# A change to a kernel

A Trainium2 kernel in Tile. Each change is traced through the code before it is run; then its result is given, and at the end why.

## The inputs

From the reference program:

~~~python
D_MODEL = 1024
BATCH = 1
SEQ = 512
DEPTH = 2
CHUNK = 64
Q_BLOCK = 128
PLE_DIM = 256
RMS_EPS = 1e-6
SB_HEADS = 8
SB_HEAD_DIM = 64
SB_WIDTH = SB_HEADS * SB_HEAD_DIM
DA_HEADS = 4
DA_HEAD_DIM = 64
DA_V_DIM = 2 * DA_HEAD_DIM
DA_QK_WIDTH = DA_HEADS * 2 * DA_HEAD_DIM
DA_WIDTH = DA_HEADS * DA_V_DIM
ROPE_THETA = 500000.0
ROPE_DIM = DA_HEAD_DIM // 4
N_GROUPS = 4
EXPERTS_PER_GROUP = 8
N_EXPERTS = N_GROUPS * EXPERTS_PER_GROUP
TOP_K = 2
EXPERT_HIDDEN = 256
MOE_BLOCK = 256
IN_SIZES = (SB_WIDTH, SB_WIDTH, SB_WIDTH, DA_QK_WIDTH, DA_QK_WIDTH, DA_WIDTH, D_MODEL, D_MODEL)
IN_WIDTH = sum(IN_SIZES)
IN_OFFSETS = tuple(int(o) for o in np.cumsum(IN_SIZES)[:-1])
DEPTH_2 = 1
EPS = 1e-6
D_FF = 2816
MLA_HEADS = 8
MLA_Q_RANK = 384
MLA_KV_RANK = 256
MLA_NOPE = 64
MLA_ROPE = 32
MLA_V = 64
MLA_THETA = 10000.0
MLA_WIDTH = MLA_HEADS * MLA_V
DIL_HEADS = 8
DIL_HEAD_DIM = 64
DIL_PATTERNS = ((128, 1), (512, 4), (2048, 16))
DIL_WIDTH = DIL_HEADS * DIL_HEAD_DIM
def setup_inputs(seed=0):
    out = dict(first_inputs(seed))
    for name, value in second_inputs(seed + 1).items():
        if name != "x":
            out[name + "_2"] = value
    return out
def setup_inputs(seed=0):
    import zlib
    import numpy as np
    out = dict(_drawn_inputs(seed))
    spreads = {}
    factors = {'b_router_group': 3.806, 'g_ple': 4.359, 'q_norm_g_2': 6.069, 'ffn2_post_g_2': 3.583}
    for name, (base, spread) in spreads.items():
        noise = np.random.default_rng([zlib.crc32(name.encode()), seed]).standard_normal(out[name].shape)
        drawn = base * np.exp(spread * noise) if base else spread * noise
        out[name] = __import__('jax').numpy.asarray(drawn.astype(out[name].dtype))
    for name, factor in factors.items():
        out[name] = (out[name] * factor).astype(out[name].dtype)
    return out
~~~

## The kernel

This version passes the check below. Parts that the changes do not touch are left out, as marked.

~~~python
import math
from contextlib import ExitStack
from itertools import chain
import ml_dtypes
import numpy as np
import concourse.bass as bass
from concourse import mybir
F = mybir.dt.float32
R = mybir.dt.float32r
BF = mybir.dt.bfloat16
I32 = mybir.dt.int32
U32 = mybir.dt.uint32
# ... lines 13 to 15 left out
S = 512
NT = 4
D = 1024
KT = 8
DEPTH = 2
EPS = 1e-6
NE = 32
CAP = 64
ROUNDS = S // CAP
NRAW, NMORE = 3, 5
NSPLIT = 2
# ... lines 27 to 56 left out
    tiles = lambda a: a.reshape(NT, 128, S).transpose(1, 0, 2)
# ... lines 58 to 60 left out
def layouts(i):
# ... lines 62 to 67 left out
    vec, at = [], {}
    def col(name, v):
        c = _cols(v)
        at[name] = (sum(x.shape[1] for x in vec), c.shape[1])
# ... lines 72 to 85 left out
    wi, br, wo, pg, pw, wr, ex = [], [], [], [], [], [], []
    two = lambda t: t.reshape(-1, 2, 128, t.shape[2]).transpose(0, 2, 1, 3).reshape(-1, 128, 2 * t.shape[2])
    for l in range(DEPTH):
# ... lines 89 to 97 left out
        wi.append(two(t[o1]))
        a, b = _stat(i["w_br_a"][l], 4), _stat(i["w_br_b"][l], 4)
        br.append(two(_pair(a, b)))
        for dst, n in ((wo, "w_o"), (pg, "w_ple_gate")):
            t = _stat(i[n][l], KT)
            dst.append(two(t))
        pw.append(_stat(i["w_ple"][l], 2).transpose(1, 0, 2).reshape(128, 2048))
        wr.append(_mov(np.concatenate([i["w_router_group"][l], i["w_router_expert"][l]], axis=1), KT))
        gu = np.concatenate([i["w_exp_gate"][l].reshape(NE, KT, 128, 256), i["w_exp_up"][l].reshape(NE, KT, 128, 256)],
                            axis=3).transpose(0, 2, 1, 3).reshape(NE, 128, 4096)
        dn = i["w_exp_down"][l].reshape(NE, 2, 128, 1024).transpose(0, 2, 1, 3).reshape(NE, 128, 2048)
        ex.append(np.concatenate([gu, dn], axis=2).reshape(NE, 128, 3, 2048).transpose(0, 2, 1, 3))
    o["w_in"], o["w_br"] = f(np.stack(wi)), f(np.stack(br))
    o["w_o"], o["w_pg"], o["w_pw"], o["w_rt"], o["w_ex"] = (f(np.stack(v)) for v in (wo, pg, pw, wr, ex))
# ... lines 112 to 118 left out
    sw = np.concatenate([kr[:, 16:32], kr[:, 0:16]], axis=1)
    t = np.concatenate([ckv, kr, sw, np.zeros((D, 64), w.dtype), cq], axis=1)
# ... lines 121 to 126 left out
    uq = np.concatenate([uq, uq[:, :, 80:96], uq[:, :, 64:80]], axis=2).reshape(384, 1024)
    o["m_uq"] = f(_stat(uq, 3).reshape(2, 4, 128, 384).transpose(0, 2, 1, 3).reshape(2, 128, 1536))
    o["m_ukv"] = f(np.concatenate([_stat(i[n + "_2"][0], 2).transpose(1, 0, 2).reshape(128, 1024) for n in ("w_uk", "w_uv")],
                                  axis=1))
# ... lines 131 to 135 left out
def weave(*parts):
    live = [[g, n, 0] for g, n in parts]
    while live:
        w = min(live, key=lambda w: (w[2] + 0.5) / w[1])
        w[2] += 1
        if next(w[0], live) is live:
            live.remove(w)
class Pool:
    def __init__(self, pool, bufs):
        self.pool, self.bufs = pool, bufs
# ... lines 146 to 164 stand in the diff
        self.t += 1
        if square:
            self.square(t, x)
    def square(self, t, x):
        b, nc = self.b, self.b.nc
        if t == 0:
            self.sum = b.kp.tile([128, S], F, tag="ssq", name=b.name("ssq"), bufs=1)
            nc.scalar.activation(self.sum, x, AF.Square)
        else:
            sq = b.kp.tile([128, S], F, tag="ta", name=b.name("sq"), bufs=2)
            nc.scalar.activation(sq, x, AF.Square)
            if t == KT - 1:
                self.sums = [self.sum, sq]
            else:
                nc.vector.tensor_add(self.sum, self.sum, sq)
    def rstd(self):
        return self.b.rstd(self.sums, D)
class Store:
    def __init__(self, b, out):
        self.b, self.out, self.t = b, out, 0
    def square(self, t, x):
        pass
    def tile(self, x, square=True, quick=False):
        self.b.nc.sync.dma_start(self.out[:, self.t], x)
        self.t += 1
class Build:
    def __init__(self, tc, I, at, taps=None):
        self.tc, self.nc, self.I, self.at, self.taps = tc, tc.nc, I, at, taps
        self.ctx = ExitStack()
        self.uid = 0
        self.cp = self.ctx.enter_context(tc.tile_pool(name="const", bufs=1))
        self.pp = self.ctx.enter_context(tc.tile_pool(name="psum", bufs=1, space=bass.MemoryType.PSUM))
        self.used = [0] * 8
        self.banks(acc=2, s=3, t=3)
        self.dp = self.ctx.enter_context(tc.tile_pool(name="dram", bufs=1, space=bass.MemoryType.DRAM))
        self.xp = self.ctx.enter_context(tc.tile_pool(name="acts", bufs=1))
        self.wp = self.ctx.enter_context(tc.tile_pool(name="weights", bufs=1))
        self.kp = self.ctx.enter_context(tc.tile_pool(name="work", bufs=1))
        self.more, self.turn = None, 0
        self.wide = False
        self.first, self.pieces = None, {}
        self.set_users, self.set_load = [], None
    def name(self, s):
        self.uid += 1
        return f"{s}_{self.uid}"
    def table(self, which):
# ... lines 211 to 213 left out
        if self.set_load is not None and not self.set_users:
# ... lines 215 to 228 left out
    def pool(self, ctx, name, side="left", **bufs):
        return Pool(ctx.enter_context(self.tc.tile_pool(name=self.name(name), bufs=1, side=side, reuse_waits="tile")), bufs)
    def xtile(self, name="x"):
        return self.xp.tile([128, S], F, tag="x", name=self.name(name), bufs=KT)
    def pair(self, name="xs"):
        return (self.xp.tile([128, S], R, tag="xh", name=self.name(name + "h"), bufs=KT),
                self.xp.tile([128, S], R, tag="xl", name=self.name(name + "l"), bufs=KT))
# ... lines 236 to 242 left out
    def ps(self, tag):
        bank = min(self.rings[tag], key=lambda i: self.used[i])
        self.used[bank] = max(self.used) + 1
        return self.pp.tile([128, 512], F, tag=f"bank{bank}", name=self.name(tag), bufs=1)
    def load(self, ap, ring=None):
        if self.first is not None:
            t, self.first = self.first, None
            return t
        if ring is None and self.more is not None:
            self.turn = (self.turn + 1) % (NRAW + NMORE)
        if ring == "more" or (ring is None and self.more is not None and self.turn >= NRAW):
            t = self.more.tile([128, 2048], F, tag="more", name=self.name("more"), bufs=NMORE)
        else:
            t = self.wp.tile([128, 2048], F, tag="raw", name=self.name("raw"), bufs=NRAW)
# ... lines 257 to 259 left out
    def split(self, raw, c0, n, lo_eng=None):
        hi = self.wp.tile([128, 1024], R, tag="whi", name=self.name("whi"), bufs=NSPLIT)
        lo = self.wp.tile([128, 1024], R, tag="wlo", name=self.name("wlo"), bufs=NSPLIT)
        src = raw[:, c0:c0 + n]
        self.nc.scalar.copy(hi[:, :n], src)
        (lo_eng or self.nc.vector).tensor_sub(lo[:, :n], src, hi[:, :n].bitcast(F))
        return hi, lo
    def split512(self, t):
        return [w[:, :512] for w in self.split(t, 0, 512)]
    def parts(self, src, hi, lo, hi_eng=None, lo_eng=None):
        if (hi_eng or self.nc.scalar) is self.nc.scalar:
            self.nc.scalar.copy(hi, src)
        else:
            hi_eng.tensor_copy(hi, src)
        (lo_eng or self.nc.vector).tensor_sub(lo, src, hi.bitcast(F))
    def mm3(self, out, wh, wl, xh, xl, first, last):
        mm = self.nc.tensor.matmul
        mm(out, wh, xh, start=first, stop=False)
        mm(out, wh, xl, start=False, stop=False)
        mm(out, wl, xh, start=False, stop=last)
    def constants(self):
        nc, cp = self.nc, self.cp
        T = lambda shape, dt, name: cp.tile(shape, dt, name=name)
        def ld(name, dt=F, once=False):
            ap = self.I[name]
            t = T(list(ap.shape), dt, "in_" + name) if not once else self.kp.tile([128, 512], F, tag="ta", name=name, bufs=2)
            t = t[:, :ap.shape[1]]
            (nc.scalar if name == "vec" else nc.sync).dma_start(t, ap)
            return t
        self.vec = ld("vec")
        k = ld("k32")
        self.ident, self.swap, self.fold, self.slots = k[:, 0:128], k[:, 128:256], k[:, 256:320], k[:, 320:320 + CAP]
        kb = ld("kbf", BF)
        self.identb, self.notbefore, self.later = kb[:, 0:128], kb[:, 128:256], kb[:, 256:384]
        self.cst, self.brt = ld("cst"), ld("brt")
        tri = ld("tri", once=True)
# ... lines 296 to 303 stand in the diff
        nc.gpsimd.tensor_copy(self.onesr, self.ones)
        nc.gpsimd.tensor_scalar(self.negones, self.ones, -1.0, None, op0=ALU.mult)
        self.lam, self.tabs = [], {}
    def lambdas(self):
        nc = self.nc
        lam = self.kp.tile([128, 512], F, tag="ta", name="lam", bufs=2)
        nc.sync.dma_start(lam, self.I["lam"])
        for l in range(DEPTH):
# ... lines 312 to 315 left out
            nc.vector.tensor_reduce(sm, pr, axis=AX.X, op=ALU.add)
# ... lines 317 to 320 left out
            nc.vector.tensor_scalar(lm[:, 1:2], lm[:, 0:1], init, -1.0, op0=ALU.add, op1=ALU.mult)
            self.lam.append(lm[:, 1:2])
    def angles(self, name, pos, inv, sign, rows, tile):
        nc = self.nc
        ang, ps = tile(F), tile(I32)
        nc.sync.dma_start(ps, self.I[pos])
        nc.vector.tensor_copy(ang, ps)
        col = lambda c: self.cst[:, c:c + 1]
        nc.vector.tensor_scalar(ang, ang, col(inv), None, op0=ALU.mult)
        co, si = tile(F), ps.bitcast(F)
        self.trig(ang, co, si, tile(F), tile(F))
        nc.vector.tensor_scalar(si, si, col(sign), None, op0=ALU.mult)
        if rows is not None:
            nc.vector.tensor_scalar(co, co, col(rows), col(rows + 1), op0=ALU.mult, op1=ALU.add)
# ... lines 335 to 342 left out
    def trig(self, ang, co, si, k, r):
# ... lines 344 to 346 left out
        nc.vector.tensor_scalar(k, k, magic, None, op0=ALU.add)
        nc.vector.tensor_scalar(k, k, -magic, None, op0=ALU.add)
        c1 = 6.28125
        c2 = float(np.float32(np.round((2 * math.pi - c1) * 2.0 ** 21) / 2.0 ** 21))
        c3 = float(np.float32(2 * math.pi - c1 - c2))
        nc.vector.scalar_tensor_tensor(r, k, -c1, ang, op0=ALU.mult, op1=ALU.add)
# ... lines 353 to 371 left out
        V = nc.vector
# ... lines 373 to 379 left out
        V.scalar_tensor_tensor(y, a, 5.0, y, op0=ALU.add, op1=ALU.mult)
# ... lines 381 to 397 left out
        nc.scalar.activation(out, pb, AF.Copy, scale=scale)
        return out
    def dense(self, acc, raw, c0, kt, xs, k0=0, first=True, last=True):
        done = 0
        while done < kt:
            n = min(kt - done, 8)
            wh, wl = self.pieces.pop((id(raw), c0), None) or self.split(raw, c0 + done * 128, n * 128)
            for j in range(n):
                k = done + j
                xh, xl = xs[k0 + k]
                s = slice(j * 128, (j + 1) * 128)
                self.mm3(acc, wh[:, s], wl[:, s], xh, xl, first and k == 0, last and k == kt - 1)
            done += n
# ... lines 411 to 418 left out
        raw = pool.tile([128, 512], F, tag="tsp", name=self.name("raw2"), bufs=2)
# ... lines 420 to 434 left out
    def roped(self, acc, scale, rb, tab, pool, tag):
        nc = self.nc
        T = lambda t: pool.tile([128, 512], F, tag=t, name=self.name(t), bufs=3)
        f, c = T("tsp"), T("ta")
        nc.vector.scalar_tensor_tensor(f, acc, scale, rb, op0=ALU.mult, op1=ALU.mult)
# ... lines 440 to 445 left out
    def both(self, f, pool, tag):
        hi = pool.tile([128, 512], R, tag=tag + "h", name=self.name(tag + "h"), bufs=4)
        lo = pool.tile([128, 512], R, tag=tag + "l", name=self.name(tag + "l"), bufs=4)
        self.parts(f, hi, lo, lo_eng=self.nc.gpsimd)
        return hi, lo
    def sticks(self, q, k, vs, m, pool, y):
        nc = self.nc
        mm = nc.tensor.matmul
# ... lines 454 to 456 left out
        rows = [slice(64 * h, 64 * h + 64) for h in heads]
        sps = {}
        for kts in ((3, 2), (1,), (0,)):
# ... lines 460 to 472 left out
            for h, z in enumerate(zs):
                ta = pool.tile([128, 512], F, tag="ta", name=self.name("ta"), bufs=2)[:, :w]
# ... lines 475 to 500 left out
    def differential(self, q, k, vs, lam, gs, pool, y):
        nc = self.nc
        mm = nc.tensor.matmul
        (qh, ql), (kh, kl) = q, k
        at = [pool.tile([128, 512], F, tag="u", name=self.name("at"), bufs=12) for _ in range(NT)]
# ... lines 506 to 520 left out
            st = pool.tile([128, 3, len(qts), 2], F, tag=f"dst{len(qts)}", name=self.name("dst"), bufs=2)
            es = []
            for j, s in enumerate(ss):
                e = pool.tile([128, 512], F, tag="ta", name=self.name("ta"), bufs=2)
# ... lines 525 to 547 left out
        of = pool.tile([128, 512], F, tag="tw", name=self.name("tw"), bufs=2)
        nc.scalar.copy(of, o)
        sq = pool.tile([128, 512], F, tag="ta", name=self.name("ta"), bufs=2)
# ... lines 551 to 553 left out
        nc.vector.scalar_tensor_tensor(y, of, gs, rb, op0=ALU.mult, op1=ALU.mult)
    def merge(self, ya, yb, back, pool, gates, branches, tile_of, rb, bias=None):
# ... lines 556 to 559 left out
        for src in (ya, yb):
            for m in range(4):
                hi = yp.tile([128, S], R, tag="yh", name=self.name("yh"), bufs=8)
                lo = yp.tile([128, S], R, tag="yl", name=self.name("yl"), bufs=8)
# ... lines 564 to 571 left out
        for m in range(KT):
# ... lines 573 to 584 left out
            hi = pool.tile([128, S], R, tag="mgh", name=self.name("mgh"), bufs=KT)
            lo = pool.tile([128, S], R, tag="mgl", name=self.name("mgl"), bufs=KT)
# ... lines 587 to 590 left out
    def mixer1(self, l, pre, back):
        nc, tc = self.nc, self.tc
        with ExitStack() as c0:
          with ExitStack() as c:
            pool = self.pool(c, "mix", ta=3, tsp=3, tw=3, **{f"sp{i}{k}": 2 for i in "hl" for k in range(3)})
            W = self.I["w_in"][l]
            xs = pre.xs
# ... lines 598 to 604 left out
            def values(c0, vs):
                vs += [U() for _ in range(NT)]
                for m in range(4):
# ... lines 608 to 610 left out
                    for t in range(NT):
                        nc.scalar.activation(vs[t][:, m * 128:(m + 1) * 128], pt[:, t * 128:(t + 1) * 128], AF.Copy,
                                             scale=r[:, t:t + 1])
# ... lines 614 to 627 left out
            def queries(m):
                raw = self.load(W[2 + m])
                qk = qks[m] = []
                for i, sc in enumerate((0.125, 1.0)):
# ... lines 632 to 634 left out
                    qk.append(self.both(f, pool, "qk"))
# ... lines 636 to 639 left out
                raw = self.load(W[6 + m])
                qk = qk2s[m] = []
                for i, sc in enumerate((0.125, 1.0)):
                    qk.append(self.roped(tile_of(raw, i), sc, rb, tab, pool, "rk"))
# ... lines 644 to 646 left out
            for m in range(4):
                ms = slice(m * 128, (m + 1) * 128)
                parts = [(self.sticks(*qks[m], va, m, pool, ya[m]), 3)]
                parts.append((self.differential(*qk2s[m], [v[:, ms] for v in vb], self.lam[l], gs, pool, yb[m]), 3))
                if m < 3:
                    parts.append((queries(m + 1), 4))
                weave(*parts)
          self.banks(acc=2, s=3, t=3)
          with ExitStack() as c:
            pool = self.pool(c, "br")
            x, merged = self.merge(ya, yb, back, pool, lambda m: self.load(W[12 + m]), lambda m: self.load(self.I["w_br"][l, m]),
                                   tile_of, rb)
            nxt = self.before_experts(l)
            for m in range(KT):
                if m % 2 == 0:
                    raw = self.load(self.I["w_o"][l, m // 2])
                acc = self.acc()
                self.dense(acc, raw, (m % 2) * 1024, KT, merged)
                nc.vector.tensor_add(x[m], acc, x[m])
                nxt.tile(x[m])
            self.wide = False
        return x, nxt
    def before_experts(self, l):
        nc = self.nc
        V = nc.vector
        self.ct, self.ce = ExitStack(), ExitStack()
        tok = self.pool(self.ct, "tok", "right")
        early = self.pool(self.ce, "early", "right")
        B = lambda shape, dt, tag, bufs=1: early.tile(shape, dt, tag=tag, name=self.name(tag), bufs=bufs)
        wf = B([128, KT, 36], F, "wf")
        nc.sync.dma_start(wf.rearrange("p k n -> p (k n)"), self.I["w_rt"][l])
        wr = B([128, KT, 128], R, "wr")
        nc.gpsimd.memset(wr.bitcast(F), 0.0)
        V.tensor_copy(wr[:, :, 0:36], wf)
        V.tensor_sub(wr[:, :, 36:72], wf, wr[:, :, 0:36].bitcast(F))
        fold36 = B([128, 36], F, "fold36")
# ... lines 683 to 689 stand in the diff
            self.turn = NRAW - 1
            with ExitStack() as c2:
                gates, rows = self.experts(l, pre, c2)
            emb = self.embed(l, c)
            pre = Ahead(self, f"g_ple{l}")
            self.combine(x, gates, rows, pre)
            self.ple(l, x, emb, pre, nxt)
            self.more = None
        return x
    def experts(self, l, pre, c):
        nc, tc = self.nc, self.tc
        mm = nc.tensor.matmul
        V = nc.vector
        W = self.I["w_ex"]
        pool = self.pool(c, "plan")
        P = lambda shape, dt, tag, bufs=1: pool.tile(shape, dt, tag=tag, name=self.name(tag), bufs=bufs)
        gates = self.kp.tile([128, 2, NT], F, tag="gates", name=self.name("gates"), bufs=1)
        wr, fold36 = self.router
        xs = pre.xs
        with ExitStack() as c2:
            ET = mybir.EngineType
            c2.enter_context(tc.manual_schedule(engines={ET.PE, ET.Activation}))
            late = self.pool(c2, "late")
            T = lambda shape, dt, tag, bufs=1: late.tile(shape, dt, tag=tag, name=self.name(tag), bufs=bufs)
            ahead = [self.load(W[l, i // 3, i % 3], "more" if i < NMORE else "raw") for i in range(NMORE + NRAW)]
            pl = self.ps("acc")
            def router(k):
# ... lines 717 to 731 stand in the diff
            lf = T([128, S], F, "lf")
            nc.scalar.copy(lf, pl)
# ... lines 734 to 741 stand in the diff
            V.tensor_tensor(L, L, self.brt[:, None, l * 36:(l + 1) * 36].to_broadcast([128, NT, 36]), op=ALU.add)
            G, E = L[:, :, 0:4], L[:, :, 4:36]
            ramp = T([128, 36], F, "ramp")
            nc.gpsimd.iota(ramp[:, 0:4], pattern=[[-1, 4]], base=4, channel_multiplier=0, allow_small_or_imprecise_dtypes=True)
            nc.gpsimd.iota(ramp[:, 4:36], pattern=[[-1, 32]], base=32, channel_multiplier=0,
                           allow_small_or_imprecise_dtypes=True)
            st = T([128, 8, NT], F, "st")
            cur = lambda a, n: a[:, :, None].to_broadcast([128, NT, n])
            row = lambda a: a[:, None, :].to_broadcast([128, NT, a.shape[-1]])
            def first(src, n, ra, mx, tag):
                V.tensor_reduce(mx, src, axis=AX.X, op=ALU.max)
                o = T([128, NT, n], F, tag)
                V.tensor_tensor(o, src, cur(mx, n), op=ALU.is_equal)
                V.tensor_mul(o, o, row(ra))
                V.tensor_reduce(st[:, 7], o, axis=AX.X, op=ALU.max)
# ... lines 757 to 760 left out
            V.tensor_scalar(sg, sg, -NEGBIG, NEGBIG, op0=ALU.mult, op1=ALU.add)
            em = T([128, NT, 32], F, "em")
            V.tensor_tensor(em.rearrange("p t (g e) -> p t g e", g=4), E.rearrange("p t (g e) -> p t g e", g=4),
                            sg[:, :, :, None].to_broadcast([128, NT, 4, 8]), op=ALU.add)
            s1 = first(em, 32, ramp[:, 4:36], st[:, 2], "s1")
            em2 = T([128, NT, 32], F, "em2")
            V.scalar_tensor_tensor(em2, s1, 3 * NEGBIG, em, op0=ALU.mult, op1=ALU.add)
            s2 = first(em2, 32, ramp[:, 4:36], st[:, 3], "s2")
            ar = T([128, NT, 32], R, "ar")
            V.tensor_add(ar, s1, s2)
            a = ar.bitcast(F)
            pr = self.ps("t")
            flat = lambda v: v.rearrange("p t e -> p (t e)")
            mm(pr[:, 0:128], self.before, flat(ar), start=True, stop=False, skip_group_check=True)
            for j in range(NT - 1):
                n = NT - 1 - j
                mm(pr[:, (j + 1) * 32:128].rearrange("p (t e) -> p t e", e=32), self.onesr,
                   ar[:, j:j + 1, :].to_broadcast([128, n, 32]), start=False, stop=False, skip_group_check=True)
            for j in range(NT):
                mm(pr[:, 128:160], self.onesr, ar[:, j], start=False, stop=(j == NT - 1), skip_group_check=True)
            rank = P([128, NT, 32], F, "rank")
            V.scalar_tensor_tensor(flat(rank), pr[:, 0:128], 1.0, flat(a), op0=ALU.add, op1=ALU.mult)
            most = P([128, 1], F, "most")
            V.tensor_reduce(most, pr[:, 128:160], axis=AX.X, op=ALU.max)
            over = P([128, 1], I32, "over")
            V.tensor_copy(over, most)
            base = T([128, NT], F, "base")
            nc.gpsimd.iota(base, pattern=[[-256, NT]], base=4096, channel_multiplier=-2, allow_small_or_imprecise_dtypes=True)
            V.tensor_tensor(em, a, cur(base, 32), op=ALU.mult)
            dest = P([128, NT, 32], R, "dest")
            V.tensor_sub(dest, em, s2)
            ge = T([128, NT, 4], F, "ge")
            V.tensor_tensor(ge, G, cur(st[:, 0], 4), op=ALU.subtract)
            self.act(ge, ge, AF.Exp)
            V.tensor_reduce(st[:, 1], ge, axis=AX.X, op=ALU.add)
            V.tensor_sub(st[:, 4], st[:, 3], st[:, 2])
            self.act(st[:, 4], st[:, 4], AF.Exp)
            V.scalar_tensor_tensor(st[:, 5], st[:, 4], 1.0, st[:, 1], op0=ALU.add, op1=ALU.mult)
            V.reciprocal(gates[:, 0], st[:, 5])
            V.tensor_mul(gates[:, 1], gates[:, 0], st[:, 4])
            rr = P([128, NT, 2], R, "rr")
            V.tensor_copy(rr[:, :, 0], r)
            V.tensor_sub(rr[:, :, 1], r, rr[:, :, 0].bitcast(F))
        self.ce.close()
        rows = self.dp.tile([2 * S, D], F, name=self.name("rows"))
# ... lines 806 to 821 stand in the diff
                    pg = self.ps("t")
                    ks = slice(k * 128, (k + 1) * 128)
                    for i, hx in enumerate(self.rows):
                        for t in range(NT):
                            mm(pg[:, i * w:(i + 1) * w], hx[:, t, ks], oh[:, t].rearrange("p e s -> p (e s)"),
                               start=(i == 0 and t == 0), stop=(i == 1 and t == NT - 1), skip_group_check=True)
                    src = pg[:, 0:2 * w].rearrange("p (i e s) -> p e i s", i=2, e=n)
                    dst = xe[k].rearrange("p e (i s) -> p e i s", i=2)
                    if k % 2:
                        V.tensor_copy(dst, src)
                    else:
                        nc.scalar.copy(dst, src)
                    if k == 0:
                        pr = self.ps("t")
                        for i in range(2):
                            for t in range(NT):
                                mm(pr[:, 0:n * CAP], rr[:, t, i:i + 1].to_broadcast([128, 128]), oh[:, t].rearrange("p e s -> p (e s)"),
                                   start=(i + t == 0), stop=(i == 1 and t == NT - 1))
                        nc.scalar.copy(rs.rearrange("p e s -> p (e s)"), pr[:, 0:n * CAP])
                    yield
            return oh, xe, rs, steps()
        def hidden(xe, weights, out):
            acc = self.ps("acc")
            for k in range(KT):
                wh, wl = weights(k)
                mm(acc, xe(k), wh, start=(k == 0), stop=False)
                mm(acc, xe(k), wl, start=False, stop=(k == KT - 1))
                if k % 2:
                    yield
            gu = P([128, 512], F, "gu", 2)
            nc.scalar.copy(gu, acc)
            out.append(gu)
        def result(gu, rs, weights, y, act):
            pf = self.ps("t")
            for j in range(4):
                mm(pf[:, j * CAP:(j + 1) * CAP], gu[:, j * 128:(j + 1) * 128], self.fold, start=True, stop=True)
            hid = P([128, 4, CAP], F, "hid", 2)
            V.tensor_tensor(hid, pf[:, 0:4 * CAP].rearrange("p (j s) -> p j s", j=4), rs[:, None, :].to_broadcast([128, 4, CAP]),
                            op=ALU.mult)
            act(hid[:, 0:2], hid[:, 0:2], AF.Silu)
            V.tensor_mul(hid[:, 0:2], hid[:, 0:2], hid[:, 2:4])
            yield
            ps = self.ps("s")
            for j in range(2):
                ws = [weights(j, i) for i in range(2)]
                for i in range(2):
                    mm(ps[i * CAP:(i + 1) * CAP], hid[:, j], ws[i], start=(j == 0), stop=(j == 1), skip_group_check=True)
            yield
            nc.scalar.copy(y[:, 0:512], ps[0:CAP])
            V.tensor_copy(y[:, 512:1024], ps[CAP:2 * CAP])
        def places(oh, i, col, n):
            pi = self.ps("t")
            for t in range(NT):
                mm(pi[:, 0:2], oh[:, t, i:i + 2].rearrange("p e s -> p (e s)"), col(t), start=(t == 0), stop=(t == NT - 1))
            idx = P([128, 1], I32, "idx", 3)
            for j in range(n):
                ss = slice(j * CAP, (j + 1) * CAP)
                V.tensor_scalar(idx[ss], pi[ss, j:j + 1], -1.0, 4096.0, op0=ALU.mult, op1=ALU.add)
            return idx
        def scatter(y, idx):
            n = y.shape[0]
            s = nc.gpsimd.indirect_dma_start(out=rows, out_offset=bass.IndirectOffsetOnAxis(ap=idx[0:n, :1], axis=0),
                                             in_=y, in_offset=None, bounds_check=2 * S - 1, oob_is_err=False)
# ... lines 885 to 892 stand in the diff
        raws, parts = {}, {}
        def split(e, n):
            if n % 2 == 0:
                raws[e, n // 2] = chunk(e, n // 2)
                if n == 2:
                    raws[e, 2] = chunk(e, 2)
            parts[e, n] = self.split(raws[e, n // 2], n % 2 * 1024, 1024)
        with tc.manual_schedule(engines={ET.PE, ET.Activation, ET.DVE}):
            out, back = [], iter(())
# ... lines 902 to 912 stand in the diff
                    y = P([128, D], F, "y", 2)
                front = hidden(lambda k: xe[k][:, i], lambda k: [w[:, k % 2 * 512:k % 2 * 512 + 512] for w in parts[e, k // 2]], out)
                split(e, 2)
                next(front)
                next(front)
                step()
                split(e, 3)
                for _ in back:
                    pass
                if done and e % 2 == 0:
                    scatter(*done)
                next(front)
                if e + 1 < NE:
                    split(e + 1, 0)
                for _ in front:
                    pass
                if e + 1 < NE:
                    split(e + 1, 1)
                step()
                back = result(out.pop(), rs[:, i], lambda j, i, e=e: raws[e, 2][:, j * 1024 + i * 512:j * 1024 + i * 512 + 512],
                              y[i % 2 * CAP:i % 2 * CAP + CAP], self.act)
                next(back)
# ... lines 935 to 970 stand in the diff
        nc = self.nc
        mm = nc.tensor.matmul
        with ExitStack() as c:
            pool = self.pool(c, "comb")
            dg = pool.tile([128, NT, 2, 128], F, tag="dgg", name=self.name("dgg"))
            for t in range(NT):
                for i in range(2):
                    nc.vector.tensor_scalar(dg[:, t, i], self.ident, gates[:, i, t:t + 1], None, op0=ALU.mult)
            for t in range(NT):
                yt = pool.tile([128, 2, D], F, tag="yt", name=self.name("yt"), bufs=3)
                nc.sync.dma_start(yt, rows[t * 256:(t + 1) * 256].rearrange("(p k) d -> p k d", k=2))
                for half in range(2):
                    pt = self.ps("s")
                    for j in range(4):
                        k = half * 4 + j
                        for i in range(2):
                            mm(pt[:, j * 128:(j + 1) * 128], yt[:, i, k * 128:(k + 1) * 128], dg[:, t, i],
# ... lines 988 to 991 left out
                    if t == NT - 1:
                        for j in range(4):
                            nxt.tile(x[half * 4 + j])
    def kept(self):
        return self.dp.tile([128, KT, S], F, name=self.name("back"))
    def sigmoid_of(self, acc, rb, pool, bias=None):
        g = pool.tile([128, S], F, tag="tg", name=self.name("tg"), bufs=4)
        self.nc.vector.tensor_mul(g, acc, rb)
        if bias is None:
            self.act(g, g, AF.Sigmoid)
# ... lines 1002 to 1023 stand in the diff
        self.ahead = [self.load(self.I["w_pg"][l, m]) for m in range(4)]
        return emb
    def ple(self, l, x, emb, pre, nxt):
        nc = self.nc
        with ExitStack() as c:
            pool = self.pool(c, "ple")
            rb = self.spread(pre.rstd())
            self.table("sigmoid_and_others")
            self.wide = True
            for m in range(KT):
                acc = self.acc()
                self.dense(acc, self.ahead[m // 2], (m % 2) * 1024, KT, pre.xs)
                g = self.sigmoid_of(acc, rb, pool)
                nc.vector.tensor_mul(g, g, emb[m])
                nc.vector.tensor_add(x[m], x[m], g)
                nxt.tile(x[m])
            self.wide = False
    def final_norm(self, x, pre, nxt):
        rb = self.spread(pre.rstd())
        g = self.g("g_final")
        for t in range(KT):
            self.nc.vector.scalar_tensor_tensor(x[t], x[t], g[:, t:t + 1], rb, op0=ALU.mult, op1=ALU.mult)
            nxt.tile(x[t])
    def post_norm(self, x, f, pre, gname, half, nxt):
        nc = self.nc
        rb = self.spread(pre.rstd(), scale=0.5 if half else 1.0)
        g = self.g(gname)
        for t in range(KT):
            nc.vector.scalar_tensor_tensor(f[t], f[t], g[:, t:t + 1], rb, op0=ALU.mult, op1=ALU.mult)
            (nc.gpsimd if t % 2 == 0 and t else nc.vector).tensor_add(x[t], x[t], f[t])
            nxt.tile(x[t], False, t < 2)
        for t in range(KT):
            nxt.square(t, x[t])
    def ffn(self, x, n, pre, nxt):
        nc = self.nc
        V = nc.vector
        NH = 22
        with ExitStack() as c:
            pool = self.pool(c, "ffn")
            xs = pre.xs
            rb = self.spread(pre.rstd())
# ... lines 1065 to 1067 left out
            for m in range(NH):
                raw = self.load(self.I[n + "_gu"][m])
                ag, au = self.acc(), self.acc()
                if m == 0:
                    self.both_dense((ag, au), raw, xs)
# ... lines 1073 to 1075 left out
                a = self.kp.tile([128, S], F, tag="ta", name=self.name("a"), bufs=2)
# ... lines 1077 to 1080 left out
                hi = pool.tile([128, S], R, tag="hh", name=self.name("hh"), bufs=NH)
                lo = pool.tile([128, S], R, tag="hl", name=self.name("hl"), bufs=NH)
# ... lines 1083 to 1099 left out
    def softmax_pair(self, q, k, rows, vs, m, scale, pool, y, cnt=None, neg=None):
        nc = self.nc
        V = nc.vector
        mm = nc.tensor.matmul
        T = lambda shape, tag, bufs: pool.tile(shape, F, tag=tag, name=self.name(tag), bufs=bufs)
# ... lines 1105 to 1146 left out
    def mixer2(self, pre, back, nxt):
        nc, tc = self.nc, self.tc
        V = nc.vector
        with ExitStack() as c0:
          xs = pre.xs
          with ExitStack() as c:
# ... lines 1153 to 1156 left out
            T = lambda shape, dt, tag, bufs: pool.tile(shape, dt, tag=tag, name=self.name(tag), bufs=bufs)
            M = lambda shape, dt, tag, bufs: mla.tile(shape, dt, tag=tag, name=self.name(tag), bufs=bufs)
# ... lines 1159 to 1167 left out
            for m in range(6):
# ... lines 1169 to 1176 left out
                if m != 2:
# ... lines 1178 to 1187 left out
                    hi, lo = (M([128, S], R, "cs", 6) if m > 2 else self.xp.tile([128, S], R, tag="x", name=self.name("cs"), bufs=KT)
# ... lines 1189 to 1210 left out
            def store(pt, rc, vst, m):
                for t in range(NT):
                    dst, src = vst[t][:, m * 128:(m + 1) * 128], pt[:, t * 128:(t + 1) * 128]
# ... lines 1214 to 1225 left out
            def split96(f, A=T):
                hi, lo = A([128, S], R, "qkh", 4), A([128, S], R, "qkl", 4)
# ... lines 1228 to 1261 left out
            M = lambda shape, dt, tag, bufs: dil.tile(shape, dt, tag=tag, name=self.name(tag), bufs=bufs)
# ... lines 1263 to 1288 left out
            for m in range(4):
                parts = [heads2(m)]
# ... lines 1291 to 1311 left out
def program(tc, I, O, at, taps=None, stop=None):
    b = Build(tc, I, at, taps)
    nc = tc.nc
    with b.ctx:
# ... lines 1316 to 1325 left out
        back = I["xT"]
        def begin(pre):
            for t in range(KT):
                pre.tile(x[t], False)
# ... lines 1330 to 1332 left out
        def second(x, pre):
            back = b.kept()
            nxt = Ahead(b, "mix_pre_g", back)
            b.ffn(x, "ffn1", pre, nxt)
            pre = Ahead(b, "ffn2_pre_g")
            x = b.mixer2(nxt, back, pre)
            b.ffn(x, "ffn2", pre, Store(b, O["out"]))
        if stop is None:
            pre = begin(Ahead(b, "g_mix0"))
            for l in range(DEPTH):
                x, pre = b.mixer1(l, pre, back)
                back = b.kept() if l + 1 < DEPTH else None
                nxt = Ahead(b, f"g_mix{l + 1}", back) if l + 1 < DEPTH else Ahead(b)
                b.moe(l, x, pre, nxt)
                pre = nxt
            nxt = Ahead(b, "ffn1_pre_g")
            b.final_norm(x, pre, nxt)
            second(x, nxt)
        elif stop == "mix":
            x, _ = b.mixer1(0, begin(Ahead(b, "g_mix0")), back)
# ... lines 1353 to 1360 left out
def kernel(**inputs):
# ... lines 1362 to 1364 left out
    lay, at = layouts({k: np.asarray(v) for k, v in inputs.items()})
    nc = bacc.Bacc("TRN2", target_bir_lowering=False, num_devices=1)
    I = {k: nc.dram_tensor(f"in_{k}_dram", v.shape, mybir.dt.from_np(v.dtype), kind="ExternalInput").ap()
# ... lines 1368 to 1374 left out
~~~

## The check

Each version is built for the chip and then run in the instruction-level simulator with its race detector on. The run must end, and the outputs must be finite and agree with the reference within bounds. A version can fail by a data race, a semaphore race, a deadlock, NaN or inf, wrong values, a read of memory that it has not written, or a refusal by the build. The simulator fills memory that was never written with NaN and refuses most reads of bytes that still belong to an earlier tile. Tile gives a tile its slot at its first write; tiles of one tag take their slots in the order in which the code first writes them, while other ready work may be reordered; a deadlock over slots is found when the kernel is built.

## Change 1, to the kernel above

~~~diff
--- before.py
+++ after.py
@@ -146,19 +146,25 @@
     def tile(self, shape, dt, tag, name, bufs=1):
         return self.pool.tile(shape, dt, tag=tag, name=name, bufs=self.bufs.get(tag, bufs))
 class Ahead:
-    def __init__(self, b, gain=None, back=None):
-        self.b, self.gain, self.back = b, gain, back
-        self.xs, self.t = [], 0
+    def __init__(self, b, gain=None, back=None, keep=None):
+        self.b, self.gain, self.back, self.keep = b, gain, back, keep
+        self.xs, self.xg, self.t = [], [], 0
     def tile(self, x, square=True, quick=False):
         b, nc, t = self.b, self.b.nc, self.t
         if self.gain is not None:
             g = b.g(self.gain)[:, t:t + 1]
             hi, lo = b.pair()
-            if quick:
-                nc.vector.tensor_scalar(hi, x, g, None, op0=ALU.mult)
+            if self.keep is not None:
+                f = self.keep.tile([128, S], F, tag="xg", name=b.name("xg"), bufs=KT)
+                nc.vector.tensor_scalar(f, x, g, None, op0=ALU.mult)
+                b.parts(f, hi, lo)
+                self.xg.append(f)
             else:
-                nc.scalar.activation(hi, x, AF.Copy, scale=g)
-            nc.vector.scalar_tensor_tensor(lo, x, g, hi.bitcast(F), op0=ALU.mult, op1=ALU.subtract)
+                if quick:
+                    nc.vector.tensor_scalar(hi, x, g, None, op0=ALU.mult)
+                else:
+                    nc.scalar.activation(hi, x, AF.Copy, scale=g)
+                nc.vector.scalar_tensor_tensor(lo, x, g, hi.bitcast(F), op0=ALU.mult, op1=ALU.subtract)
             self.xs.append((hi, lo))
         if self.back is not None:
             nc.sync.dma_start(self.back[:, t], x)
@@ -296,8 +302,6 @@
         self.ones = T([128, 128], F, "ones")
         nc.gpsimd.memset(self.ones, 1.0)
         self.negtri, self.before = T([128, 128], R, "negtri"), T([128, 128], R, "before")
-        self.identr = T([128, 128], R, "identr")
-        nc.gpsimd.tensor_copy(self.identr, self.ident)
         self.negones, self.onesr = T([128, 128], R, "negones"), T([128, 128], R, "onesr")
         nc.gpsimd.tensor_copy(self.negtri, tri[:, 0:128])
         nc.gpsimd.tensor_copy(self.before, tri[:, 128:256])
@@ -683,7 +687,7 @@
         V.tensor_add(fold36, self.ident[:, 0:36], self.ident[:, 36:72])
         self.router = wr, fold36
         self.rows = [tok.tile([128, NT, D], R, tag=tag, name=self.name(tag)) for tag in ("hth", "htl")]
-        return Ahead(self, f"g_ffn{l}")
+        return Ahead(self, f"g_ffn{l}", keep=early)
     def moe(self, l, x, pre, nxt):
         with ExitStack() as c:
             self.more = self.pool(c, "more")
@@ -717,15 +721,14 @@
                 mm(pl, wr[:, k], xs[k][0], start=(k == 0), stop=False)
                 mm(pl, wr[:, k], xs[k][1], start=False, stop=(k == KT - 1))
             def to_rows(k):
-                for part, dst in zip(xs[k], self.rows):
-                    pk = self.ps("s")
-                    for t in range(NT):
-                        ts = slice(t * 128, (t + 1) * 128)
-                        mm(pk[:, ts], part[:, ts], self.identr, start=True, stop=True)
-                    nc.scalar.copy(dst[:, :, k * 128:(k + 1) * 128], pk.rearrange("p (t f) -> p t f", f=128))
+                pk = self.ps("s")
+                for t in range(NT):
+                    ts = slice(t * 128, (t + 1) * 128)
+                    nc.tensor.transpose(pk[:, ts], pre.xg[k][:, ts], self.ident)
+                self.parts(pk.rearrange("p (t f) -> p t f", f=128), *(w[:, :, k * 128:(k + 1) * 128] for w in self.rows))
             for k in range(KT - 1):
                 router(k)
-            for k in range(2):
+            for k in range(KT - 1):
                 to_rows(k)
             r = pre.rstd()
             router(KT - 1)
@@ -734,8 +737,7 @@
             pt = self.ps("t")
             for t in range(NT):
                 mm(pt[:, t * 36:(t + 1) * 36], lf[0:72, t * 128:(t + 1) * 128], fold36[0:72], start=True, stop=True)
-            for k in range(2, KT):
-                to_rows(k)
+            to_rows(KT - 1)
             L = T([128, NT, 36], F, "L")
             V.tensor_tensor(L, pt[:, 0:NT * 36].rearrange("p (t e) -> p t e", t=NT), r[:, :, None].to_broadcast([128, NT, 36]),
                             op=ALU.mult)
@@ -806,16 +808,17 @@
         ep = self.pool(c, "exp")
         P = lambda shape, dt, tag, bufs=1: ep.tile(shape, dt, tag=tag, name=self.name(tag), bufs=bufs)
         self.table("silu_and_others")
+        GR = 4
         scat = []
         tags = ["xh", "xl"]
         def gather(n, rk):
-            oh = P([128, NT, n, CAP], R, "oh", 2)
+            oh = P([128, NT, GR, CAP], R, "oh", 2)[:, :, :n]
             for t in range(NT):
                 V.tensor_tensor(oh[:, t], self.slots[:, None, :].to_broadcast([128, n, CAP]),
                                 rk[:, t, :, None].to_broadcast([128, n, CAP]), op=ALU.is_equal)
             tags.reverse()
-            xe = [self.xp.tile([128, n, 128], R, tag=tags[0], name=self.name("xe"), bufs=KT) for k in range(KT)]
-            rs = P([128, n, CAP], F, "rs", 2)
+            xe = [self.xp.tile([128, GR, 128], R, tag=tags[0], name=self.name("xe"), bufs=KT)[:, :n] for k in range(KT)]
+            rs = P([128, GR, CAP], F, "rs", 2)[:, :n]
             def steps():
                 w = n * CAP
                 for k in range(KT):
@@ -885,8 +888,39 @@
             for o in scat:
                 tc.declare_no_dep(s.ins, o.ins, reason="each slot has a row of its own")
             scat.append(s)
-        GR = 4
-        nxt = gather(GR, rank[:, :, 0:GR])
+        groups = [range(0, 2)] + [range(e, min(e + GR, NE)) for e in range(2, NE, GR)]
+        take = lambda g: gather(len(g), rank[:, :, g.start:g.stop])
+        v = nc.values_load(over[0:1, 0:1], min_val=0, max_val=S)
+        with tc.If(v > CAP):
+            rk2 = P([128, NT, NE], F, "rk2")
+            rc, dc = P([128, NT, 2], F, "rc"), P([128, NT, 2], R, "dc")
+            nc.gpsimd.memset(rc, -1.0)
+            V.tensor_copy(rk2, rank)
+            with tc.For_i(1, ROUNDS, 1) as rnd:
+                V.tensor_scalar(rk2, rk2, float(-CAP), None, op0=ALU.add)
+                with tc.If(v > rnd * CAP):
+                    with tc.For_i(0, NE, 1) as e:
+                        V.tensor_copy(rc[:, :, 0:1], rk2[:, :, bass.ds(e, 1)])
+                        V.tensor_copy(dc, dest[:, :, bass.ds(e, 1)].bitcast(F).to_broadcast([128, NT, 2]))
+                        oh, xe, rs, steps = gather(2, rc)
+                        for _ in steps:
+                            pass
+                        idx = places(oh, 0, lambda t: dc[:, t], 1)
+                        y = P([128, D], F, "y", 2)
+                        def piece(q, i):
+                            t = self.kp.tile([128, S], F, tag="ta", name=self.name("piece"), bufs=2)
+                            nc.sync.dma_start(t, W[l, bass.ds(e, 1), q, :, i * 512:i * 512 + 512].rearrange("o p n -> (o p) n"))
+                            return t
+                        out = []
+                        for _ in hidden(lambda k: xe[k][:, 0], lambda k: self.split512(piece(k // 4, k % 4)), out):
+                            pass
+                        for _ in result(out[0], rs[:, 0], lambda j, i: piece(2, 2 * j + i), y[0:CAP],
+                                        nc.scalar.activation):
+                            pass
+                        nc.gpsimd.indirect_dma_start(
+                            out=rows, out_offset=bass.IndirectOffsetOnAxis(ap=idx[0:CAP, :1], axis=0),
+                            in_=y[0:CAP], in_offset=None, bounds_check=2 * S - 1, oob_is_err=False)
+        nxt = take(groups[0])
         for _ in nxt[3]:
             pass
         chunk = lambda e, q: ahead.pop(0) if ahead else self.load(W[l, e, q])
@@ -902,11 +936,17 @@
             split(0, 0)
             split(0, 1)
             for e in range(NE):
-                i = e % GR
+                g = next(g for g in groups if e in g)
+                i = e - g.start
                 if i == 0:
                     oh, xe, rs, _ = nxt
-                    nxt = gather(GR, rank[:, :, e + GR:e + 2 * GR]) if e + GR < NE else None
-                step = lambda: nxt and next(nxt[3])
+                    n = groups.index(g) + 1
+                    nxt = take(groups[n]) if n < len(groups) else None
+                    if nxt is None:
+                        self.embedding(l, tags[1])
+                def step():
+                    for _ in range(KT // len(g) // 2 if nxt else 0):
+                        next(nxt[3])
                 if e % 2 == 0:
                     done = (y, idx) if e else None
                     idx = places(oh, i, lambda t: dest[:, t, e:e + 2], 2)
@@ -935,36 +975,6 @@
             for _ in back:
                 pass
             scatter(y, idx)
-        v = nc.values_load(over[0:1, 0:1], min_val=0, max_val=S)
-        with tc.If(v > CAP):
-            rk2 = P([128, NT, NE], F, "rk2")
-            rc, dc = P([128, NT, 2], F, "rc"), P([128, NT, 2], R, "dc")
-            nc.gpsimd.memset(rc, -1.0)
-            V.tensor_copy(rk2, rank)
-            with tc.For_i(1, ROUNDS, 1) as rnd:
-                V.tensor_scalar(rk2, rk2, float(-CAP), None, op0=ALU.add)
-                with tc.If(v > rnd * CAP):
-                    with tc.For_i(0, NE, 1) as e:
-                        V.tensor_copy(rc[:, :, 0:1], rk2[:, :, bass.ds(e, 1)])
-                        V.tensor_copy(dc, dest[:, :, bass.ds(e, 1)].bitcast(F).to_broadcast([128, NT, 2]))
-                        oh, xe, rs, steps = gather(2, rc)
-                        for _ in steps:
-                            pass
-                        idx = places(oh, 0, lambda t: dc[:, t], 1)
-                        y = P([128, D], F, "y", 2)
-                        def piece(q, i):
-                            t = self.xp.tile([128, S], F, tag=tags[1], name=self.name("piece"), bufs=KT)
-                            nc.sync.dma_start(t, W[l, bass.ds(e, 1), q, :, i * 512:i * 512 + 512].rearrange("o p n -> (o p) n"))
-                            return t
-                        out = []
-                        for _ in hidden(lambda k: xe[k][:, 0], lambda k: self.split512(piece(k // 4, k % 4)), out):
-                            pass
-                        for _ in result(out[0], rs[:, 0], lambda j, i: piece(2, 2 * j + i), y[0:CAP],
-                                        nc.scalar.activation):
-                            pass
-                        nc.gpsimd.indirect_dma_start(
-                            out=rows, out_offset=bass.IndirectOffsetOnAxis(ap=idx[0:CAP, :1], axis=0),
-                            in_=y[0:CAP], in_offset=None, bounds_check=2 * S - 1, oob_is_err=False)
         self.ct.close()
         return gates, rows
     def combine(self, x, gates, rows, nxt):
@@ -1002,22 +1012,22 @@
         else:
             self.act(g, g, AF.Sigmoid, bias=bias)
         return g
+    def embedding(self, l, tag):
+        T = lambda dt: self.xp.tile([128, S], dt, tag=tag, name=self.name("pe"), bufs=KT)
+        self.emb = []
+        for t in range(2):
+            f, hi, lo = T(F), T(R), T(R)
+            self.nc.sync.dma_start(f, self.I["pT"][l, :, t])
+            self.parts(f, hi, lo)
+            self.emb.append((hi, lo))
     def embed(self, l, c):
         nc = self.nc
-        pool = self.pool(c, "emb")
+        pool = self.pool(c, "emb", "right")
         pw = self.load(self.I["w_pw"][l])
-        ps = []
-        for t in range(2):
-            pf = pool.tile([128, S], F, tag="pf", name=self.name("pf"), bufs=2)
-            nc.sync.dma_start(pf, self.I["pT"][l, :, t])
-            hi = pool.tile([128, S], R, tag="ph", name=self.name("ph"), bufs=2)
-            lo = pool.tile([128, S], R, tag="pl", name=self.name("pl"), bufs=2)
-            self.parts(pf, hi, lo)
-            ps.append((hi, lo))
         emb = []
         for m in range(KT):
             acc = self.acc()
-            self.dense(acc, pw, m * 256, 2, ps)
+            self.dense(acc, pw, m * 256, 2, self.emb)
             e = pool.tile([128, S], F, tag="emb", name=self.name("emb"), bufs=KT)
             nc.scalar.copy(e, acc)
             emb.append(e)
~~~

### Trace

1. The hunks, in order.
- `Ahead` gains `keep`, `xg`; a kept tile is `f` [128,512] F, tag `xg`, 8 bufs in pool `early`.
- `identr` is removed from the constants.
- `before_experts` returns `Ahead(..., keep=early)`.
- `to_rows` becomes four fp32 transposes into one `s` bank, then `parts` into `hth`/`htl`; seven calls now precede `rstd`, one follows.
- `gather` allocates `oh`, `xe`, `rs` at GR=4 and slices to n.
- The overflow `tc.If` block moves ahead of the main loop; `piece` goes to `kp` tag `ta`.
- Groups become sizes 2,4,...,4,2; `step` is rewritten; `embedding` is called in the last group.
- `embed` uses `self.emb` and a right-side pool.

2. Kept tiles. `f` is written by `nc.vector.tensor_scalar(f, x, g, ...)`, then `b.parts(f, hi, lo)` makes `hi` on ScalarE and `lo` on VectorE. `xg` has 8 buffers and t runs 0 to 7, so no slot recurs. Does `early` still live when `to_rows(7)` reads `pre.xg[7]`? `self.ce.close()` stands after the `late` block, so it does.

3. The transposes. `nc.tensor.transpose(pk[:, ts], pre.xg[k][:, ts], self.ident)` has F data, F identity, F output: four 128-column pieces fill 512 fp32, one bank. `self.ident` is a slice of the loaded `k32`. Nothing accumulates over them, so the flag clearing within the bank that the Trainium skill's PSUM page describes costs no data. The evacuation then runs `scalar.copy(hi, src)` and `tensor_sub(lo, src, hi)`. Two engines read one bank, and that page counts even read against read as a collision; here the subtraction takes `hi` as an input, so it follows the copy. Only one of its inputs is in PSUM, as VectorE requires.

4. Could the manual order of PE and Activation lock there? For k=0,1,2 the three `s` banks are taken; k=3 waits on copy and subtraction of k=0. That copy stands earlier on Activation than anything dependent on k=3, and DVE is unpinned in that block. k=6 repeats this. `to_rows(7)` needs xg[7], produced in the mixer before `experts`. No cycle.

5. `identr`: the printed uses were all in the old `to_rows`. Whether a left-out line names it cannot be seen.

6. Space. The `late` phase now holds early = 1152 + 4096 + 160 + 16384 = 21792 bytes, and the printed late tiles are about 2048 + 576 + 160 + 128 + 64 + 2560 + 32 + 64 = 5632; together 27424. The passing `exp` phase held oh 8192, rs 2048, gu 4096, hid 2048, y 8192, idx 96, rk2 512 and rc/dc 64 = 25248 over the same base. The new `late` phase exceeds that by 2176, less 512 for `identr`: about 1.6 KiB. The visible base is xp 49152, wp 40960, more 40960, tok 32768, plan 1120, so 192384 with early and late, against roughly 212992. That leaves 20608 for `const` and `kp`, whose full contents are left out. Visible there: ta 4096, ssq 2048, k32 1536, kbf 768, five 512-byte matrices. The total cannot be formed; nothing printed overruns.

7. Slices in `gather`. With n=2, `oh[:, t]` is [128,2,64] with strides 64 and 1, so `"p e s -> p (e s)"` still merges. `xe[k]` sliced is [128,2,128], and `src` uses w=128, so `pg[:, 0:256]`. With n=4, `pg[:, 0:512]` fills its bank. `rs` sliced is contiguous over 128 columns. All of them are written to the sliced width before being read at it.

8. Groups: 0–1, 2–5, 6–9, ..., 26–29, 30–31, nine in all. `step` runs `KT // len(g) // 2`: for size 2 it is 2, called twice per expert over two experts, 8; for size 4 it is 1, twice over four experts, 8. `steps` yields exactly 8 times, so all of `xe` is produced and no StopIteration arises. At 26–29 the next group has size 2 and still takes 8 steps. In the last group `nxt` is None and the count is 0. Starts are even, so `i % 2` equals `e % 2` and `oh[:, t, i:i + 2]` stays inside n.

9. Do slots recur safely? At i=0 the next `oh` takes the previous group's slot; its last reader, `places` at that group's last even expert, came earlier. `rs` of the previous group is read by `result`'s first part, run by `next(back)` at the end of the previous iteration. `xe` alternates tags, so its next writer meets the tiles of a finished group.

10. Overflow block moved. `rk2` copies `rank`, so the main loop's `rank` is intact. The traced `gather(2, rc)` reverses `tags` to `xl`; group 0 then takes `xh`, group 1 `xl`. Earlier holders are `pre.xs`, last read by `router`. The eight `ahead` loads hold all raw and more slots across the block; does the block need one? `piece` takes `kp` `ta`, and `split` takes only `whi`/`wlo`, which nothing holds yet. So no.

11. `piece` has two slots. `result` makes two per j: j=0 fills both, two matmuls release them, and j=1 refills. In `hidden` each piece is freed after its split. The last earlier `ta` holder of note, `sq` in `self.sums`, is consumed by `pre.rstd()` in `late`. Sound.

12. Scatters. Overflow rows are written before the main scatters; `scat` does not include them, so `declare_no_dep` removes no edge against them, and rank splits give distinct rows. Unfilled slots get 4096, beyond `bounds_check`. The combine reads `rows` later. `self.table("silu_and_others")` still precedes the block's Silu; the body of `table` is left out.

13. Embedding. At e=30, `tags[0]` is the tag of the last gather (30–31, now read), and `tags[1]` that of 26–29, whose last matmuls were in e=29. Six tiles take six of eight slots. The Activation copy waits on the DMA, which waits on PE work issued earlier: no cycle. `embed` reads `self.emb` before `combine` allocates new pairs, so those wait for its matmuls and later proceed. The `emb` pool on the right opens after `ct` and `ce` have closed and stays until `moe` ends.

14. Weighing. No fault is met in the printed lines. The remaining doubts are the space peak of step 6 and a left-out use of `identr`. The riskiest new access is the embedding's write into `tags[1]` during the last group, closed by `tags.reverse()` together with the last `take`, which leaves that tag to the finished group. The forecast is that the version passes.

Verdict before the run: it passes the check (chance of passing: 77 in 100).

### Result

The version passed the check.

## Why change 1 passed

A near version deadlocked:

~~~text
DeadlockException: Deadlock detected!
Tile raw_978_4653 (needed by I-4654, InstDMACopy from kernel.py::264) is waiting for a slot of tag 'raw' of pool 'weights' (bufs=3); all of that tag's slots are held by raw_760_3688, raw_761_3690, raw_762_3692.
Tile xe_880_4253 (needed by I-4293, InstTensorCopy from kernel.py::836) is waiting for a slot of tag 'xl' of pool 'acts' (bufs=8); all of that tag's slots are held by xe_799_3875, xe_800_3876, xe_801_3877, xe_802_3878, xe_803_3879, xe_804_3880, xe_805_3881, xe_806_3882.
[cut]
~~~

From that version to this one:

~~~diff
--- before.py
+++ after.py
@@ -891,7 +891,4 @@
         groups = [range(0, 2)] + [range(e, min(e + GR, NE)) for e in range(2, NE, GR)]
         take = lambda g: gather(len(g), rank[:, :, g.start:g.stop])
-        nxt = take(groups[0])
-        for _ in nxt[3]:
-            pass
         v = nc.values_load(over[0:1, 0:1], min_val=0, max_val=S)
         with tc.If(v > CAP):
@@ -924,4 +921,7 @@
                             out=rows, out_offset=bass.IndirectOffsetOnAxis(ap=idx[0:CAP, :1], axis=0),
                             in_=y[0:CAP], in_offset=None, bounds_check=2 * S - 1, oob_is_err=False)
+        nxt = take(groups[0])
+        for _ in nxt[3]:
+            pass
         chunk = lambda e, q: ahead.pop(0) if ahead else self.load(W[l, e, q])
         raws, parts = {}, {}
~~~

The weak place is the parity of `tags.reverse()`. Tracing the overflow block calls `gather` once, whether or not `v > CAP` holds at run time. `tags` starts as `["xh", "xl"]`, so in the passing order the block's `gather(2, rc)` takes `xl`, `take(groups[0])` takes `xh` and `take(groups[1])` takes `xl`. Successive main groups thus alternate. Group 1's `xe` tiles need slots of the overflow tiles, whose readers all come earlier.

The near version called `nxt = take(groups[0])` before `with tc.If(v > CAP):`. Group 0 then took `xl`, the block took `xh`, and group 1 took `xl` again while expert 1 still had to read group 0. The message shows this: `xe_880_4253` waits for `xl`, and eight tiles, `xe_799_3875` to `xe_806_3882`, hold all its slots; by count and tag they are likely group 0's.

Under the manual order of PE, Activation and DVE, group 1's first copies into `xe` stand before `split(e + 1, 0)` and the `hidden` of expert 1 that would free those slots. The `raw` wait is likely a consequence, since the preloaded chunks that hold `raw`, which belong to experts 1 and 2, are then never consumed. The rule comes from the code and the stated slot order: a slot is freed only after its tile's last reader.

On a chip. No chip run of this version is shown, and a pass in the simulator leaves that open.

The trace in hindsight. The forecast was right. Steps 9 and 10 decided it: step 10 counted the block's reversal ("group 0 then takes `xh`, group 1 `xl`"), and step 9 set the alternation against the last readers. Step 14 named the embedding's write as the riskiest access; the near run points instead to the first main groups, a matter of emphasis. Step 5 rested on left-out lines for `identr`, and step 6 could not form the space total and never looked at the phase in which the `br` pool is open beside `early`. The pass settles both doubts: the build found `identr` unused and the space sufficient.

To carry over. When a block that calls a tag-flipping allocator is moved past another such call, list the tag of each call in traced order, including calls inside a runtime `If`, and check that each new holder meets only tiles whose readers are already issued.
